# A change to a kernel

A Trainium2 kernel in Tile. Each change is traced through the code before it is run; then its result is given, and at the end why.

## The inputs

From the reference program:

~~~python
D_MODEL = 1024
BATCH = 1
SEQ = 1024
DEPTH = 1
DEC_BATCH = 8
DEC_SEQ = 4
PAST_LEN = 4096
PAGE_SIZE = 128
GDN_HEADS = 8
GDN_DK = 64
GDN_DV = 64
GDN_CONV = 4
GDN_CHUNK = 64
GDN_QK_DIM = GDN_HEADS * GDN_DK
GDN_V_DIM = GDN_HEADS * GDN_DV
GDN_CONV_DIM = 2 * GDN_QK_DIM + GDN_V_DIM
MLA_HEADS = 8
MLA_NOPE = 64
MLA_ROPE = 32
MLA_V = 64
MLA_KV_RANK = 128
MLA_Q_DIM = MLA_HEADS * (MLA_NOPE + MLA_ROPE)
ROPE_THETA = 10000.0
ATTN_Q_BLOCK = 128
MIX_WIDTH = GDN_V_DIM + MLA_HEADS * MLA_V
IN_SPLITS = (GDN_CONV_DIM, GDN_V_DIM, GDN_HEADS, GDN_HEADS, MLA_Q_DIM, MLA_KV_RANK, MLA_ROPE)
IN_DIM = sum(IN_SPLITS)
D_FF = 2816
N_MOD = 9
NORM_EPS = 1e-6
kernel_name = "hybrid_gdn_mla_macaron_adaln_step"
~~~

The reference program's inputs, by name, type and shape:

~~~text
x_prompt: float32 [1, 1024, 1024]
x_sample: float32 [8, 4, 1024]
cache_ckv: float32 [1, 320, 128, 128]
cache_krope: float32 [1, 320, 128, 32]
state_conv: float32 [1, 8, 3, 1536]
state_gdn: float32 [1, 8, 8, 64, 64]
page_table: int32 [8, 32]
c_prompt: float32 [1, 1024]
c_sample: float32 [8, 1024]
ada_w: float32 [1, 1024, 9216]
ada_b: float32 [1, 9216]
norm_ffn1: float32 [1, 1024]
ffn1_wi: float32 [1, 1024, 5632]
ffn1_wo: float32 [1, 2816, 1024]
norm_mix: float32 [1, 1024]
w_in: float32 [1, 1024, 2992]
gdn_conv_w: float32 [1, 4, 1536]
gdn_a_log: float32 [1, 8]
gdn_dt_bias: float32 [1, 8]
gdn_norm: float32 [1, 64]
mla_qn_norm: float32 [1, 64]
mla_qr_norm: float32 [1, 32]
mla_ckv_norm: float32 [1, 128]
mla_kr_norm: float32 [1, 32]
mla_kn_norm: float32 [1, 64]
mla_w_uk: float32 [1, 128, 8, 64]
mla_w_uv: float32 [1, 128, 8, 64]
w_out: float32 [1, 1024, 1024]
norm_ffn2: float32 [1, 1024]
ffn2_wi: float32 [1, 1024, 5632]
ffn2_wo: float32 [1, 2816, 1024]
~~~

## The kernel

This version passes the check below. Parts that the changes do not touch are left out, as marked.

~~~python
from contextlib import ExitStack
import numpy as np
import concourse.bass as bass
import concourse.tile as tile
from concourse import mybir
F32 = mybir.dt.float32
F32R = mybir.dt.float32r
I32 = mybir.dt.int32
AF = mybir.ActivationFunctionType
ALU = mybir.AluOpType
AX = mybir.AxisListType
PSUM = bass.MemoryType.PSUM
DRAM = bass.MemoryType.DRAM
P = 128
D = 1024
KT = D // P
NP = 1024
NSEQ = 8
NQ = 4
NS = NSEQ * NQ
NT = NP + NS
NB = 3
BW = NT // NB
NTL = 9
NMOD = 9
NROW = 1 + NSEQ
EPS = 1e-6
H = 8
PAST = 4096
CH = 2
ORDER = "k0 k1 m0 m1 m2 k2 k3 c0 I0 m3 m4 m5 F0 q0 q1 q2 q3 v0 v1 v2 v3 z0 z1 z2 z3"
PSQ = 3
# ... lines 33 to 38 stand in the diff
class Banks:
    def __init__(self, **pools):
        self.pools = pools
    def tile(self, shape, dtype, tag, name):
        return self.pools[tag].tile(shape, dtype, tag=tag, name=name)
class Kernel:
    def __init__(self, tc, ins, outs, dbg=None):
        self.tc, self.nc, self.i, self.o = tc, tc.nc, ins, outs
# ... lines 47 to 50 left out
    def pool(self, name, **kw):
        return self.ctx.enter_context(self.tc.tile_pool(reuse_waits="tile", name=name, **kw))
    def split(self, raw, shape, lo_eng=None):
# ... lines 54 to 56 left out
        nc.scalar.copy(hi, raw)
# ... lines 58 to 61 left out
    def load_cols(self, w, c0, n):
        raw = self.wraw.tile([P, KT, P], F32, tag="wraw", name="wraw")
        self.nc.sync.dma_start(out=raw[:, :, :n], in_=w[:, c0:c0 + n].rearrange("(k p) c -> p k c", p=P))
        return raw
    def load_rows(self, w, r0):
        raw = self.wraw.tile([P, D], F32, tag="wraw", name="wraw")
        self.nc.sync.dma_start(out=raw, in_=w[r0:r0 + P, :])
        return raw
    def mm3(self, out, whi, wlo, ahi, alo, first, last):
# ... lines 71 to 73 left out
        nc.tensor.matmul(out, wlo, ahi, start=False, stop=last)
# ... lines 75 to 86 left out
    def weights(self):
        e = ExitStack()
        self.wraw = e.enter_context(self.tc.tile_pool(reuse_waits="tile", name="wraw", bufs=3))
        self.wsp = e.enter_context(self.tc.tile_pool(reuse_waits="tile", name="wsp", bufs=1))
        return e
    def residents(self):
        e = ExitStack()
        xp = e.enter_context(self.tc.tile_pool(reuse_waits="tile", name="xp", bufs=1, side="right"))
# ... lines 95 to 97 left out
        return tp.tile(shape, F32, tag="r", name=name, bufs=self.rbufs)
    def segs(self, c0, n):
        out, at = [], c0
        while at < c0 + n:
            b = at // BW
            m = min((b + 1) * BW, c0 + n) - at
            out.append((b, at - b * BW, m, at - c0))
# ... lines 105 to 152 left out
    def ada(self, m0, nm, tp, ps, tag, bufs=0):
# ... lines 154 to 156 left out
        for j in range(2 * nm):
            c0 = m0 * D + j * 512
            for kp in range(4):
                raw = (tp.tile([P, 2, 512], F32, tag="adaw", name="adaw", bufs=bufs) if bufs
                       else self.wraw.tile([P, 2, 512], F32, tag="wraw", name="adaw"))
                nc.sync.dma_start(out=raw, in_=w[kp * 256:(kp + 1) * 256, c0:c0 + 512].rearrange("(k p) c -> p k c", p=P))
# ... lines 163 to 168 left out
        nc.scalar.copy(row[:np_], acc[:np_])
# ... lines 170 to 173 left out
        for j in range(2 * nm):
            m, k0 = m0 + j // 2, (j % 2) * 4
            nc.vector.tensor_tensor(out=self.modT[:, m, k0:k0 + 4, :], in0=pt[:, :, j, 0:NROW],
                                    in1=bias[:, m, k0:k0 + 4].unsqueeze(2).to_broadcast([P, 4, NROW]), op=ALU.add)
        for m in range(m0, m0 + nm):
# ... lines 179 to 188 left out
    def norm(self, mscale, mshift, tp, ps, between=None):
        nc = self.nc
        W = BW // 4
        ss = ps.tile([P, 512], F32, tag="C", name="ss")
# ... lines 193 to 211 left out
        for b in range(NB):
            x = self.xb[b]
            rb = ps.tile([P, 512], F32, tag="B" if b == 2 else "C", name="rb")
# ... lines 215 to 219 left out
            if n < BW:
# ... lines 221 to 226 left out
                nc.scalar.copy(hi[:, :, n:], t)
                nc.vector.tensor_tensor(out=lo[:, :, n:], in0=t, in1=f(hi[:, :, n:]), op=ALU.subtract)
            for k in range(KT):
# ... lines 230 to 233 left out
                if k in LOP:
                    nc.scalar.activation(t[:, :n], t[:, :n], AF.Identity, bias=sh)
                    nc.scalar.copy(hi[:, k, :n], t[:, :n])
# ... lines 237 to 241 left out
    def residual(self, b, d, m, ps, tp):
        nc = self.nc
        x = self.xb[b]
        n = BW if b < NB - 1 else BW - NS
        nc.vector.scalar_tensor_tensor(out=x[:, d, :n], in0=ps[:, :n], scalar=self.modT[:, m, d, 0:1], in1=x[:, d, :n],
                                       op0=ALU.mult, op1=ALU.add)
        if n < BW:
            t = tp.tile([P, NS], F32, tag="rt", name="rt", bufs=2)
# ... lines 250 to 256 stand in the diff
        def up(ff):
            gw = self.split(self.load_cols(wi, ff * P, P), (KT, P))
            uw = self.split(self.load_cols(wi, F + ff * P, P), (KT, P))
            res = []
            for b in range(NB):
                pg = ps.tile([P, 2, 512], F32, tag="A", name="pg")
                for g, (whi, wlo) in enumerate((gw, uw)):
                    for k in range(KT):
                        self.mm3(pg[:, g, :BW], whi[:, k, :], wlo[:, k, :], self.hhi[b][:, k, :], self.hlo[b][:, k, :], k == 0, k == KT - 1)
                    if g == 0:
                        hook(3.5)
                s = tp.tile([P, BW], F32, tag="fs", name="fs", bufs=2)
                nc.scalar.activation(s, pg[:, 0, :BW], AF.Silu)
                a = tp.tile([P, BW], F32, tag="fa", name="fa", bufs=2)
                nc.vector.tensor_tensor(out=a, in0=s, in1=pg[:, 1, :BW], op=ALU.mult)
                hl = tp.tile([P, 2, BW], F32R, tag="a", name="ahl", bufs=8)
                nc.scalar.copy(hl[:, 0], a)
                nc.vector.tensor_tensor(out=hl[:, 1], in0=a, in1=f(hl[:, 0]), op=ALU.subtract)
# ... lines 275 to 281 stand in the diff
                    po = ps.tile([P, 512], F32, tag="B", name="po")
                    for n, (ff, act) in enumerate(chunk):
                        self.mm3(po[:, :BW], ws[n][0][:, d * P:(d + 1) * P], ws[n][1][:, d * P:(d + 1) * P],
# ... lines 285 to 291 stand in the diff
        for c in chunks:
            cur = []
            for n, ff in enumerate(c):
                cur.append((ff, up(ff)))
# ... lines 296 to 305 stand in the diff
                for k in range(4):
                    nc.tensor.transpose(pt[:n, k, :], self.xb[b][:, 4 * g + k, cb:cb + n], self.ident)
                nc.vector.tensor_copy(yt[:n, 512 * g:512 * g + 512], pt[:n].rearrange("p a b -> p (a b)"))
            for r, m, p, t0 in parts:
                nc.sync.dma_start(out=self.rows_of(self.o["y_prompt"], self.o["y_sample"], p, t0, m), in_=yt[r:r + m])
    def key_tables(self, tp, ps, tag):
        nc, i = self.nc, self.i
# ... lines 313 to 331 left out
    def split_small(self, src, name, tmp, pool):
        nc = self.nc
        raw = tmp([P, 512], "sraw")
# ... lines 335 to 343 left out
    def proj_weights(self, eng=None):
# ... lines 345 to 347 left out
        m = sum(n for _, n in pieces)
        raw = self.wraw.tile([P, KT, P], F32, tag="wraw", name="wraw")
        at = 0
        for c0, n in pieces:
            nc.sync.dma_start(out=raw[:, :, at:at + n], in_=w[:, c0:c0 + n].rearrange("(k p) c -> p k c", p=P))
# ... lines 353 to 355 left out
        nc.scalar.copy(hi[:, :, :m], raw[:, :, :m])
        (eng or nc.gpsimd).tensor_tensor(out=lo[:, :, :m], in0=raw[:, :, :m], in1=f(hi[:, :, :m]), op=ALU.subtract)
        return hi, lo, m
    def proj(self, evac, ps, post=None):
        self.waiting.append((evac, post))
# ... lines 361 to 363 left out
        while self.worder and len(self.wready) < 3:
            self.wready.append(self.proj_weights())
        for b in range(NB):
            for (evac, post), (hi, lo, m) in zip(self.waiting, self.wready):
# ... lines 368 to 371 left out
                if b == NB - 1 and post is not None:
                    (self.active if n == 1 else self.held).append(post)
                if n == 1:
                    self.hook()
        del self.wready[:n]
        self.waiting = []
    def hook(self):
        done = object()
        for g in list(self.active):
            if next(g, done) is done:
                self.active.remove(g)
    def to_row(self, row):
        def evac(b, pp, m):
            self.nc.scalar.copy(row[:m, b * BW:(b + 1) * BW], pp[:m, :BW])
        return evac
    def to_tokens(self, row, m, ps, sink):
        nc = self.nc
        for t0, n, sz in ((0, 4, P), (4, 4, P), (8, 1, NS)):
            pt = ps.tile([P, 4, P], F32, tag="B", name="ptk")
            for t in range(n):
                c0 = (t0 + t) * P
                nc.tensor.transpose(pt[:sz, t, :m], row[:m, c0:c0 + sz], self.ident[:m, :m])
            sink(t0, n, sz, pt)
    def rsqrt(self, y, v, t):
        nc = self.nc
        nc.vector.tensor_scalar(y.bitcast(I32), v.bitcast(I32), -0.5, float(0x5f3759df), ALU.mult, ALU.add)
        for _ in range(3):
# ... lines 399 to 401 left out
    def pow_rs(self, out, ss, n, scale, tp, post=None, bufs=2):
# ... lines 403 to 412 left out
    def mixer_consts(self, mp, tp, ps):
# ... lines 414 to 418 left out
        self.convw = mp.tile([P, 4, 12], F32, name="convw")
        nc.vector.tensor_copy(self.convw, pt[:, 0, 0:48].rearrange("p (j m) -> p j m", m=12))
        st = tp.tile([24, 1536], F32, tag="stc", name="stc")
        nc.scalar.dma_start(out=st, in_=i["state_conv"][0].rearrange("s j c -> (s j) c"))
        self.stT = mp.tile([P, 12, 24], F32, name="stT")
        pt = ps.tile([P, 512], F32, tag="B", name="pt")
        for m in range(12):
# ... lines 426 to 431 stand in the diff
            setattr(self, nm, t)
        self.cpsel = mp.tile([P, 2, P], F32, name="cpsel")
        nc.vector.memset(self.cpsel, 0.0)
        for cp in range(2):
            nc.vector.memset(self.cpsel[cp * 64:cp * 64 + 64, cp, :], 1.0)
        self.g_q = mp.tile([P, 96], F32, name="g_q")
        for n, nm, d in ((0, "mla_qn_norm", 64), (64, "mla_qr_norm", 32)):
            nc.scalar.dma_start(out=self.g_q[:, n:n + d], in_=i[nm][0].rearrange("(o n) -> o n", o=1).to_broadcast([P, d]))
        self.g_ckv = self.bcast_load(mp, i["mla_ckv_norm"][0], P, "g_ckv")
        self.g_kr = self.bcast_load(mp, i["mla_kr_norm"][0], 32, "g_kr")
        self.g_kn = self.bcast_load(mp, i["mla_kn_norm"][0], 64, "g_kn")
        self.g_alog = self.bcast_load(mp, i["gdn_a_log"][0], H, "g_alog")
        self.g_dt = self.bcast_load(mp, i["gdn_dt_bias"][0], H, "g_dt")
    def gates(self, row, mp, tp, ps):
        nc = self.nc
        tb = mp.tile([P, NTL, 48], F32, name="tb")
# ... lines 448 to 453 left out
        sh = [P, NTL, H]
        new = lambda name: mp.tile(sh, F32, name=name)
# ... lines 456 to 478 left out
        al = mp.tile([P, H], F32, name="al")
# ... lines 480 to 488 left out
        self.gc = mp.tile([P, 8, H], F32, name="gc")
# ... lines 490 to 492 left out
        self.egc = mp.tile([P, 8, H], F32, name="egc")
# ... lines 494 to 496 left out
        self.ekd = mp.tile([P, 8, H], F32, name="ekd")
        nc.scalar.activation(self.ekd.rearrange("p t h -> p (t h)"), kd, AF.Exp)
        self.begc = mp.tile([P, 8, H], F32, name="begc")
        nc.vector.tensor_tensor(out=self.begc, in0=self.egc, in1=self.beta[:, 0:8, :], op=ALU.mult)
        self.eglS = mp.tile([P, 8, 2, 4], F32, name="eglS")
# ... lines 502 to 505 left out
        pb = ps.tile([P, 512], F32, tag="B", name="pb")
        bt = self.beta[:, 0:8, :].rearrange("p t h -> p (t h)")
        for cp in range(2):
            q = slice(cp * 64, cp * 64 + 64)
            nc.tensor.matmul(pb[q, 0:64], bt[q, :], self.ident[q, q], start=True, stop=True)
        nc.vector.tensor_copy(self.bi, pb[:, 0:64])
        nc.vector.tensor_copy(self.betaK, self.beta[:, 0:8, :])
        self.alpha = mp.tile([NS, H], F32, name="alpha")
# ... lines 514 to 516 left out
    def decay(self, m, mp, tp, ps):
# ... lines 518 to 542 left out
    def conv(self, m, tp, ps, post):
        nc = self.nc
        W = NP + 3 + 7 * NSEQ
        raw = self.r(tp, [P, W], "raw")
        sraw = raw[:, NP + 3:].rearrange("p (s r) -> p s r", r=7)
        def evac(b, pp, mm):
            n = BW if b < NB - 1 else BW - NS
            nc.scalar.copy(raw[:, 3 + b * BW:3 + b * BW + n], pp[:, :n])
            if n < BW:
                nc.scalar.copy(sraw[:, :, 3:7], pp[:, n:BW].rearrange("p (s q) -> p s q", q=NQ))
        self.proj(evac, ps, post(raw))
    def taps(self, m, raw, tp):
# ... lines 555 to 562 stand in the diff
        n = W - 3
        nc.scalar.activation(y[:, :n], raw[:, 0:n], AF.Copy, scale=self.convw[:, 0, m:m + 1])
        for j in range(1, 4):
            nc.vector.scalar_tensor_tensor(out=y[:, :n], in0=raw[:, j:j + n], scalar=self.convw[:, j, m:m + 1], in1=y[:, :n],
                                           op0=ALU.mult, op1=ALU.add)
        nc.scalar.activation(raw[:, :NP], y[:, :NP], AF.Silu)
        nc.scalar.activation(raw[:, NP:NT].rearrange("p (s q) -> p s q", q=NQ), y[:, NP + 3:W].rearrange("p (s r) -> p s r", r=7)[:, :, 0:4], AF.Silu)
        return raw, y
    def tok_l2(self, yt, post, tp, ps):
        nc = self.nc
        tok = self.r(tp, [P, NTL, 2, 64], "tok")
        ss = tp.tile([P, NTL * 2], F32, tag="tss", name="tss", bufs=2)
        nc.gpsimd.memset(ss[:, 16:18], 1.0)
        def sink(t0, n, sz, pt):
# ... lines 577 to 580 left out
            nc.scalar.copy(tok[:sz, t0:t0 + n].rearrange("p t r d -> p t (r d)"), pv)
        self.to_tokens(yt, P, ps, sink)
        rs = tp.tile([P, NTL * 2], F32, tag="trs", name="trs", bufs=2)
        self.pow_rs(rs, ss, NTL * 2, 1.0, tp, post)
# ... lines 585 to 594 left out
    def channels(self, tok, ps, out):
        nc = self.nc
        for g in range(2):
# ... lines 598 to 600 left out
            nc.scalar.copy(out[:, 512 * g:512 * (g + 1)], pt)
    def pair_products(self, lT, rT, dm, ps):
        nc = self.nc
        for r in range(2):
            pk = ps.tile([P, 8, 64], F32, tag="B", name="pk")
            q = slice(r * 64, r * 64 + 64)
            for t in range(8):
                for cp in range(2):
                    c0 = t * P + cp * 64
                    nc.tensor.matmul(pk[cp * 64:cp * 64 + 64, t, :], lT[q, c0:c0 + 64], rT[q, c0:c0 + 64], start=True, stop=True)
# ... lines 611 to 616 left out
    def dram(self):
        dp = self.pool("dram", bufs=1, space=DRAM)
# ... lines 619 to 622 left out
        self.qr_d = t("qr_d", [NTL, P, 768])
        self.v_d = t("v_d", [8, P, 512])
        self.a_d = t("a_d", [P, 8, H, 64])
        self.t_d = t("t_d", [P, 2, 32, 32])
        self.tn_d = t("tn_d", [P, 32, 32])
        self.smp_d = t("smp_d", [3, NQ, NSEQ, 512])
        self.smps_d = t("smps_d", [2, NQ, NSEQ, H])
        self.smpo_d = t("smpo_d", [NQ, NSEQ, 512])
        self.z_d = t("z_d", [4, P, NT])
# ... lines 632 to 646 stand in the diff
        dm = self.load_dm(m, tp)
        yield
        a = self.pair_products(kT, kT, dm, ps)
# ... lines 650 to 663 stand in the diff
        self.nc.sync.dma_start(out=kT, in_=self.kT_d[m])
        dm = self.load_dm(m, tp)
        yield
        self.channels(qd, ps, yt)
        self.nc.sync.dma_start(out=self.qd_d[m], in_=yt[:, :NP])
        yield
        self.to_dram(self.qk_d, m, self.pair_products(kT, qT, dm, ps))
    def load_dm(self, m, tp):
        dm = self.r(tp, [P, 8, 2, 64], "dml")
        self.nc.sync.dma_start(out=dm.rearrange("p t r i -> p (t r i)"), in_=self.dm_d[m])
        return dm
# ... lines 675 to 681 stand in the diff
                for r in range(2):
                    nc.vector.tensor_tensor(out=tok[:, t0:t0 + n, r, :], in0=pt[:, 0:n, r * 64:r * 64 + 64],
                                            in1=self.beta[:, t0:t0 + n, 2 * m + r].unsqueeze(2).to_broadcast([P, n, 64]), op=ALU.mult)
            else:
                nc.vector.tensor_copy(tok[:sz, 8].rearrange("p r d -> p (r d)"), pt[:sz, 0, :])
        self.to_tokens(yt, P, ps, sink)
        self.to_dram(self.vb_d, m, tok[:, 0:8])
        self.smp_out(2, m, tok)
    def invert(self, tp, rp):
        nc = self.nc
        M = tp.tile([P, 2, 32, 32], F32, name="M")
        low = self.r(rp, [P, 32, 32], "low")
        nc.sync.dma_start(out=low.rearrange("p a b -> p (a b)"), in_=self.i["k_low"].to_broadcast([P, 1024]))
        for b in range(2):
            for cp in range(2):
                r = cp * 64 + b * 32
                with nc.allow_non_contiguous_dma(reason="rows of 32 words"):
                    nc.sync.dma_start(out=M[cp * 64:cp * 64 + 64, b], in_=self.a_d[r:r + 32, :, :, b * 32:b * 32 + 32].rearrange("j t h i -> (t h) j i"))
        yield
        nc.gpsimd.tensor_tensor(out=M, in0=M, in1=self.bi.rearrange("p (b i) -> p b i", b=2).unsqueeze(2).to_broadcast([P, 2, 32, 32]), op=ALU.mult)
        yield
        yield
        for b in range(2):
            nc.gpsimd.memset(M[:, b].rearrange("p c i -> p (c i)")[:, 0::33], 1.0)
        for j in range(31):
            n, w = 31 - j, j + 1
            sh = [P, 2, n, w]
            t = tp.tile([P, 2 * n * w], F32, tag="inv", name="inv", bufs=1)
            tv = t.rearrange("p (b i c) -> p b i c", b=2, c=w)
            nc.vector.tensor_tensor(out=tv, in0=M[:, :, j, 0:w].unsqueeze(2).to_broadcast(sh), in1=M[:, :, j, j + 1:].unsqueeze(3).to_broadcast(sh), op=ALU.mult)
            nc.vector.tensor_tensor(out=M[:, :, j + 1:, 0:w], in0=M[:, :, j + 1:, 0:w], in1=tv, op=ALU.subtract)
            yield
        for b in range(2):
            X = self.r(rp, [P, 32, 32], "X")
            nc.gpsimd.tensor_tensor(out=X, in0=M[:, b].rearrange("p i c -> p c i"), in1=low.rearrange("p i c -> p c i"), op=ALU.mult)
            nc.sync.dma_start(out=self.t_d[:, b], in_=X)
            yield
        X = self.r(rp, [P, 32, 32], "X")
        nc.gpsimd.tensor_tensor(out=X, in0=M[:, 0], in1=low, op=ALU.mult)
        nc.sync.dma_start(out=self.tn_d, in_=X)
        yield
    def rope(self, r, n, out, tp, t0=0):
# ... lines 724 to 754 left out
        self.proj(self.to_row(row), ps, self.mla_q_post(m, row, tp, ps))
    def mla_q_post(self, m, row, tp, ps):
        nc = self.nc
        yield
        tok = self.r(tp, [P, NTL, P], "mqt")
        def sink(t0, n, sz, pt):
            nc.scalar.copy(tok[:sz, t0:t0 + n, :], pt[:sz, 0:n, :])
        self.to_tokens(row, P, ps, sink)
        nc.sync.dma_start(out=self.qr_d[0:8, :, m * P:(m + 1) * P].rearrange("t p c -> p t c"), in_=tok[:, 0:8])
        nc.sync.dma_start(out=self.qr_d[8, :NS, m * P:(m + 1) * P], in_=tok[:NS, 8])
    def mla_q_finish(self, t, rp, tp):
        nc = self.nc
        sz = P if t < 8 else NS
        q = self.r(rp, [P, 1, H, 96], "mq")
        if sz < P:
            nc.vector.memset(q, 0.0)
        qf = q.rearrange("p t h d -> p (t h d)")
        nc.sync.dma_start(out=qf[:sz], in_=self.qr_d[t, :sz])
        sq = self.r(rp, [P, H, 96], "mqs")
        nc.scalar.activation(sq, q[:, 0], AF.Square)
        ss = tp.tile([P, 3, 2, H], F32, tag="hs2", name="hs2", bufs=2)
        for n, (d0, d1) in enumerate(((0, 64), (64, 96))):
            nc.vector.tensor_reduce(out=ss[:, 0, n], in_=sq[:, :, d0:d1], axis=AX.X, op=ALU.add)
            nc.vector.tensor_scalar(ss[:, 0, n], ss[:, 0, n], 1.0 / (d1 - d0), EPS, ALU.mult, ALU.add)
        yield
        self.rsqrt(*(ss[:, n].rearrange("p a h -> p (a h)") for n in (1, 0, 2)))
        for n, (d0, d1) in enumerate(((0, 64), (64, 96))):
            nc.vector.tensor_tensor(out=q[:, 0, :, d0:d1], in0=q[:, 0, :, d0:d1], in1=ss[:, 1, n].unsqueeze(2).to_broadcast([P, H, d1 - d0]), op=ALU.mult)
        nc.gpsimd.tensor_tensor(out=q[:, 0], in0=q[:, 0], in1=self.g_q.unsqueeze(1).to_broadcast([P, H, 96]), op=ALU.mult)
        yield
        self.rope(q[:, :, :, 64:96], H, q[:, :, :, 64:96], tp, t)
        if sz == P:
            nc.sync.dma_start(out=self.qc_d[t], in_=qf)
        else:
            nc.gpsimd.tensor_copy(self.qs, q[:NS, 0])
        yield
    def mla_c(self, tp, mp, ps, rp):
        nc, o = self.nc, self.o
        row = self.r(rp, [P, NT], "ckr")
        self.proj(self.to_row(row), ps, self.mla_c_post(row, tp, mp, ps, rp))
    def mla_c_post(self, row, tp, mp, ps, rp):
        nc, o = self.nc, self.o
        yield
        c = self.r(rp, [P, NTL, 1, P], "ctok")
        nc.vector.memset(c[:, 8], 0.0)
        def sink(t0, n, sz, pt):
            nc.scalar.copy(c[:sz, t0:t0 + n, 0, :], pt[:sz, 0:n, :])
# ... lines 802 to 810 left out
        for t0, n, sz in ((0, 4, P), (4, 4, P), (8, 1, NS)):
# ... lines 812 to 815 left out
            nc.scalar.copy(self.cTh[:, t0 * P:t0 * P + w], pt[:, :w])
            nc.vector.tensor_tensor(out=self.cTl[:, t0 * P:t0 * P + w], in0=pt[:, :w], in1=f(self.cTh[:, t0 * P:t0 * P + w]), op=ALU.subtract)
            if t0 == 8:
                nc.scalar.copy(self.csT, pt[:, :NS])
# ... lines 820 to 822 left out
        self.kr = mp.tile([P, NTL, 1, 32], F32, name="kr")
# ... lines 824 to 828 left out
        for t in range(NTL):
# ... lines 830 to 841 left out
            if sz < P:
                nc.gpsimd.tensor_copy(self.rsn, rs[:NS])
                continue
# ... lines 845 to 847 left out
            nc.scalar.copy(v, pv)
# ... lines 849 to 852 left out
            nc.gpsimd.tensor_copy(kc[:, :, 64:96], self.kr[:, t, :, :].to_broadcast([P, H, 32]))
            nc.sync.dma_start(out=self.kc_d[t], in_=kc.rearrange("p h d -> p (h d)"))
    def proj_z(self, m, tp, ps):
        nc = self.nc
        zt = self.r(tp, [P, NT], "zt")
        self.proj(lambda b, pp, mm: nc.scalar.activation(zt[:, b * BW:(b + 1) * BW], pp[:, :BW], AF.Silu), ps)
        nc.sync.dma_start(out=self.z_d[m], in_=zt)
    def mixer_start(self):
        self.rbufs = 9
        self.wready, self.active, self.held = [], [], []
        self.waiting, self.together_n = [], 3
        first = {"k": 512, "q": 0, "v": 1024, "c": 2832, "m": 2064, "z": 1536}
        self.worder = [[(2048, 16), (2960, 32)]] + [[(first[t[0]] + int(t[1]) * P, P)] for t in ORDER.split() if t[0] in first]
        while len(self.wready) < 3:
            self.wready.append(self.proj_weights(WENG and self.nc.vector))
    def mixer_in(self):
        nc, tc = self.nc, self.tc
        order = ORDER.split()
        c = self.keep
        self.eglK = c.tile([P, 17, 4], F32, name="eglK")
        self.bi = c.tile([P, 64], F32, name="bi")
        self.betaK = c.tile([P, 8, H], F32, name="betaK")
        self.qs = c.tile([NS, H, 96], F32, name="qs")
        self.cs = c.tile([NS, P], F32, name="cs")
# ... lines 877 to 883 stand in the diff
                if t[0] == "k":
                    self.conv(4 + m, tp, ps, lambda raw: self.gdn_k(m, raw, tp, ps))
                elif t[0] == "q":
                    self.conv(m, tp, ps, lambda raw: self.gdn_q(m, raw, tp, ps))
                elif t[0] == "v":
                    self.conv(8 + m, tp, ps, lambda raw: self.gdn_v(m, raw, tp, ps))
                elif t[0] == "c":
                    self.mla_c(ml, mp, ps, tp)
                elif t[0] == "m":
                    self.mla_q(m, tp, ps)
                elif t[0] == "z":
                    self.proj_z(m, tp, ps)
                elif t[0] == "I":
                    self.active.append(self.invert(ml, tp))
                elif t[0] == "F":
                    self.active.append(self.in_turn([self.mla_q_finish(t, tp, ml) for t in range(NTL)]))
            with tc.tile_pool(reuse_waits="tile", name="tw0", bufs=1) as t0:
                row = self.r(tp, [P, NT], "bakr")
                self.proj(self.to_row(row), ps)
                start(order.pop(0), None)
                start(order.pop(0), None)
                self.mixer_consts(mp, t0, ps)
                self.active.append(self.in_turn([self.gates(row, mp, t0, ps)] + [self.decay(m, mp, tp, ps) for m in range(2)]))
                while order[0][0] == "m":
                    start(order.pop(0), None)
                while self.active:
                    self.hook()
            self.active = [self.in_turn([self.decay(m, mp, tp, ps) for m in range(2, 4)])] + self.held
            with tc.tile_pool(reuse_waits="tile", name="ml", bufs=1) as ml:
                self.wuv = self.split_small(self.i["mla_w_uv"][0].rearrange("r h d -> r (h d)"), "wuv", lambda s, nm: self.r(tp, s, nm), ml)
                for t in order:
# ... lines 915 to 918 left out
                        self.conv(m, tp, ps, lambda raw: self.gdn_q(m, raw, tp, ps))
                    elif t[0] == "v":
                        self.conv(8 + m, tp, ps, lambda raw: self.gdn_v(m, raw, tp, ps))
                    elif t[0] == "c":
                        self.mla_c(ml, mp, ps, tp)
                    elif t[0] == "m":
                        self.mla_q(m, tp, ps)
                    elif t[0] == "z":
                        self.proj_z(m, tp, ps)
                    elif t[0] == "I":
                        self.active.append(self.invert(ml, tp))
                    elif t[0] == "S":
                        self.active.append(self.gdn_sample(tp))
                    elif t[0] == "F":
                        self.active.append(self.in_turn([self.mla_q_finish(t, tp, ml) for t in range(NTL)]))
                nc.vector.tensor_copy(self.eglK[0:64, 0:16, :], self.eglS[0:64].rearrange("p t c q -> p (t c) q"))
                nc.vector.tensor_copy(self.eglK[64:P, 1:17, :], self.eglS[64:P].rearrange("p t c q -> p (t c) q"))
                while self.active:
                    self.hook()
                for g in range(3):
                    pt = ps.tile([P, 4, P], F32, tag="B", name="pnc")
                    for m in range(4):
                        nc.tensor.transpose(pt[:27, m, :], self.ncv[:, 4 * g + m, :], self.ident)
                    nv = self.r(tp, [27, 512], "ncvo")
                    nc.vector.tensor_copy(nv, pt[:27].rearrange("p m c -> p (m c)"))
# ... lines 944 to 949 stand in the diff
    def mix_tiles(self):
        self.mix = [self.hp.tile([P, KT, BW], F32, tag=f"hi{b}", name=f"mix{b}") for b in range(NB)]
    def mix_at(self, k, rows, c0, n):
        return [(self.mix[b][rows, k, cb:cb + m], off, m) for b, cb, m, off in self.segs(c0, n)]
    def mix_split(self, b, tp):
        nc = self.nc
        m = self.mix[b]
# ... lines 957 to 961 left out
        for k in range(0, KT, 2):
            nc.scalar.copy(hi[:, k:k + 2], m[:, k:k + 2])
            nc.vector.tensor_tensor(out=lo[:, k:k + 2], in0=m[:, k:k + 2], in1=f(hi[:, k:k + 2]), op=ALU.subtract)
        return hi, lo
    def gdn_out(self, o, sz, c0, tp, ps, tag):
# ... lines 967 to 981 left out
        nc.sync.dma_start(out=zt[:, :, :sz], in_=self.z_d[:, :, c0:c0 + sz].rearrange("m p c -> p m c"))
        for v, off, n in self.mix_at(slice(0, 4), slice(0, P), c0, sz):
            nc.vector.scalar_tensor_tensor(out=v, in0=pt[:, :, off:off + n], scalar=self.g_gdn, in1=zt[:, :, off:off + n], op0=ALU.mult, op1=ALU.mult)
    def scan_gen(self, tp, ps, tag):
        nc = self.nc
        S = tp.tile([P, 4, 64], F32, tag="S", name="S0", bufs=2)
# ... lines 988 to 990 left out
        def prep(T):
# ... lines 992 to 995 left out
            us = tp.tile([P, H, 32], F32, tag="sU", name="sU", bufs=1)
# ... lines 997 to 1006 left out
            for cp in range(2):
# ... lines 1008 to 1011 left out
                nc.vector.scalar_tensor_tensor(out=us[r1], in0=pU[r1], scalar=-1.0, in1=self.betaK[r1, T, :].unsqueeze(2).to_broadcast([32, H, 32]), op0=ALU.mult, op1=ALU.mult)
                for h in range(H):
                    nc.tensor.matmul(pV[r0, h, :], us[r1, h, :], tt[r1, h, 32:64], start=True, stop=True)
                nc.scalar.copy(tt[r0, :, 32:64], pV[r0])
# ... lines 1016 to 1021 left out
            for cp in range(2):
# ... lines 1023 to 1025 left out
                nc.scalar.copy(d["w"][:, cp], pw)
# ... lines 1027 to 1030 left out
            for cp in range(2):
                for hp in range(2):
# ... lines 1033 to 1035 left out
                    nc.scalar.copy(st[s][half(cp)], pu[half(cp)].rearrange("p (q r) d -> p q r d", r=2)[:, :, hp, :])
# ... lines 1037 to 1039 left out
        for s in range(17):
# ... lines 1041 to 1053 left out
            last = S
            S = tp.tile([P, 4, 64], F32, tag="S", name="S", bufs=2)
            srows = allp or half(act[0][0])
            if not allp:
                other = half(1 - act[0][0])
                nc.vector.tensor_copy(S[other], last[other])
            nc.vector.tensor_tensor(out=S[srows], in0=last[srows], in1=self.eglK[srows, s, :].unsqueeze(2).to_broadcast([srows.stop - srows.start, 4, 64]), op=ALU.mult)
# ... lines 1061 to 1068 left out
            for hp, n in act:
                d, cp = ds[n // 2], n % 2
                for q in range(4):
                    nc.tensor.matmul(po[half(cp), q, :], d["qd"][half(hp), q, cp * 64:cp * 64 + 64], last[half(hp), q, :], start=True, stop=True)
            for hp, n in act:
                nc.scalar.copy(ds[n // 2]["o"][half(n % 2), :, hp, :], po[half(n % 2)])
# ... lines 1075 to 1090 left out
    def gdn_sample(self, tp, ps, tag):
# ... lines 1092 to 1110 left out
        def sums(out):
            n = 32
            while n > 1:
# ... lines 1114 to 1118 left out
        for t in range(NQ):
# ... lines 1120 to 1125 left out
            yield from sums(vp)
# ... lines 1127 to 1135 left out
            yield from sums(o[:, t, :])
# ... lines 1137 to 1144 left out
    def mla_prompt_gen(self, tp, ps):
# ... lines 1146 to 1156 left out
        for r in range(2):
            for g in range(2):
                cs = slice(512 * g, 512 * g + 512)
                nc.scalar.copy(qk[r]["khi"][96:104, cs], one[96:104])
                nc.scalar.copy(qk[r]["klo"][96:104, cs], zero[96:104])
# ... lines 1162 to 1164 left out
        def prep(h):
# ... lines 1166 to 1174 left out
            for n in ("q", "k"):
                hi, lo = T[n + "hi"], T[n + "lo"]
                for g in range(2):
# ... lines 1178 to 1181 left out
                    nc.scalar.copy(hi[:96, cs], pt[:96])
# ... lines 1183 to 1185 left out
            for qi in range(8):
                qc = slice(qi * P, qi * P + P)
                for c in range(0, qi + 1, 4):
# ... lines 1189 to 1196 left out
                    if qi == 5 and c == 0:
                        nc.scalar.copy(vhi[:, :, o], v)
# ... lines 1199 to 1203 left out
            for g in range(2):
# ... lines 1205 to 1208 left out
                nc.scalar.copy(T["qhi"][96:104, cs], t[96:104])
                nc.vector.tensor_tensor(out=T["qlo"][96:104, cs], in0=t[96:104], in1=f(T["qhi"][96:104, cs]), op=ALU.subtract)
            yield
        late, done, pas = [], [], {}
        def pv(h, qc, k, off, hi, lo):
            vhi, vlo = va[h % 2]
            if k == 0:
                pas[h, qc] = ps.tile([P, 512], F32, tag="V", name="pa")
            last = k == ORDER[qc][-1]
            self.mm3(pas[h, qc][:, off:], vhi[:, k], vlo[:, k], hi[:, off:], lo[:, off:], k == 0, last)
            if last:
                raw = tp.tile([P, 512], F32, tag="rc", name="rc", bufs=2)
                nc.scalar.copy(raw, pas.pop((h, qc)))
                done.append([2, h, qc, raw])
        def finish(h, qc, raw):
# ... lines 1224 to 1229 left out
            pb = ps.tile([P, 512], F32, tag="B", name="pb")
            for t in range(4):
                nc.tensor.matmul(pb[rows, t * P:t * P + P], rl[:, t:t + 1].to_broadcast([P, 64]), self.ident, start=True, stop=True)
            for v, o, n in self.mix_at(4 + h // 2, rows, qc * 512, 512):
                nc.vector.tensor_tensor(out=v, in0=pb[rows, o:o + n], in1=raw[rows, o:o + n], op=ALU.mult)
        def behind(lag):
            if len(late) > lag:
                pv(*late.pop(0))
            for d in list(done):
                d[0] -= 1
                if d[0] < 0:
                    finish(*d[1:])
                    done.remove(d)
        ORDER = ((0, 3, 2, 1), (0, 7, 6, 5, 1, 2, 3, 4))
        def products(h):
            T = qk[h % 2]
            for qc in range(2):
                for k in ORDER[qc]:
# ... lines 1248 to 1258 left out
                    nc.scalar.copy(hi[:, off:], pf[:, off:])
                    nc.gpsimd.tensor_tensor(out=lo[:, off:], in0=pf[:, off:], in1=f(hi[:, off:]), op=ALU.subtract)
                    late.append((h, qc, k, off, hi, lo))
                    behind(2)
                    yield
        for _ in prep(0):
            yield
        for h in range(H):
            nxt = prep(h + 1) if h + 1 < H else iter(())
            for _ in products(h):
                for _ in range(2):
                    next(nxt, None)
                yield
            for _ in nxt:
                yield
        while late or done:
            behind(0)
            yield
    def sample_gen(self, tp, ps):
# ... lines 1278 to 1280 left out
        B = lambda shape, name: ps.tile(shape, F32, tag="B", name=name)
# ... lines 1282 to 1288 left out
        def fetch():
# ... lines 1290 to 1292 left out
            if c % 2 == 0:
                krs.append(T([P, 16, 32], "krh", tag="krh", bufs=3))
            pieces.append(T([P, 8 * P], "ck", tag="ck", bufs=NBUF))
# ... lines 1296 to 1310 left out
        for g in range(2):
            pt = B([P, 512], "pwk")
            for h in range(4):
                c0 = (4 * g + h) * 64
                nc.tensor.transpose(pt[:64, h * P:(h + 1) * P], wuk[:, c0:c0 + 64], self.ident)
            nc.vector.tensor_copy(wukT[:, 4 * g:4 * g + 4, :], pt[:64].rearrange("p (h r) -> p h r", h=4))
            yield
        pa = B([P, H, NSEQ, NQ], "pqa")
        for h in range(H):
            nc.tensor.matmul(pa[:, h].rearrange("p s q -> p (s q)"), wukT[:, h, :], qsT[0:64, h, :], start=True, stop=True)
        qah, qal = (tp.tile([P, NSEQ, H, NQ], F32R, name=n) for n in ("qah", "qal"))
        qabs = T([P, NSEQ, H, NQ], "qabs", tag="sc", bufs=1)
        nc.vector.tensor_copy(qabs, pa.rearrange("p h s q -> p s h q"))
# ... lines 1324 to 1366 left out
        for _ in range(NBUF):
# ... lines 1368 to 1371 left out
        def half(s, g, pS, ss):
# ... lines 1373 to 1377 left out
            nc.scalar.copy(rx.rearrange("p j (a q) -> p (j a) q", q=NQ), rs.unsqueeze(2).to_broadcast([P, P, NQ]))
# ... lines 1379 to 1383 left out
            nc.scalar.copy(kT, pK)
# ... lines 1385 to 1391 left out
            nc.scalar.copy(sc, pR)
# ... lines 1393 to 1398 left out
            if g == 1:
                yield from soft(s)
        def soft(s):
# ... lines 1402 to 1410 left out
            for g in range(2):
# ... lines 1412 to 1414 left out
                nc.scalar.copy(pr[:, g].rearrange("p j m a -> p (j m a)"), pt)
# ... lines 1416 to 1424 left out
            for _ in range(4):
# ... lines 1426 to 1431 left out
        prev = None
        for n in range(8 * NSEQ + 1):
            cur = None
            if n < 8 * NSEQ:
                while len(pieces) <= n // 4 * 2 + 1:
# ... lines 1437 to 1444 left out
                nc.scalar.copy(hi, pt)
# ... lines 1446 to 1449 left out
            if prev is not None:
                pn, phi, plo = prev
# ... lines 1452 to 1468 left out
                if m == 3:
                    beside.append(half(s, g, pS, ss))
            prev = cur
        while beside:
# ... lines 1473 to 1525 left out
    def together(self, gens, filler):
        gens = [[0.0, *g] for g in gens]
        fill = [0.0, *filler]
        while gens:
            for g in [fill] + gens:
                g[0] += g[2]
                while g[0] >= 1:
# ... lines 1533 to 1536 left out
    def mixer_heads(self):
        nc, tc, i = self.nc, self.tc, self.i
        self.mix_tiles()
        with tc.tile_pool(reuse_waits="tile", name="mc", bufs=1) as mc:
# ... lines 1541 to 1554 left out
            with tc.tile_pool(reuse_waits="tile", name="sq", bufs=1, side="right") as sq, tc.tile_pool(reuse_waits="tile", name="psq", bufs=PSQ, space=PSUM) as pq:
                smp = self.sample_gen(sq, pq)
                with tc.tile_pool(reuse_waits="tile", name="mpp", bufs=1) as mp, tc.tile_pool(reuse_waits="tile", name="psm", bufs=1, space=PSUM) as ps:
                    with tc.manual_schedule(engines={mybir.EngineType.Pool}):
                        self.together([(self.mla_prompt_gen(mp, ps), 1)], (smp, RATIO[0]))
                with tc.tile_pool(reuse_waits="tile", name="sc", bufs=1) as sp, tc.tile_pool(reuse_waits="tile", name="pss", bufs=7 - PSQ, space=PSUM) as ps:
                    with tc.manual_schedule(engines={mybir.EngineType.Pool}):
                        self.together([(self.scan_gen(sp, ps, "S"), 1), (self.gdn_sample(sp, ps, "S"), RATIO[2])], (smp, RATIO[1]))
                    for _ in smp:
                        pass
    def mixer_out(self, tp, ps, after):
        wo = self.i["w_out"][0]
# ... lines 1567 to 1572 left out
        load = lambda d: self.split(self.load_cols(wo, d * P, P), (KT, P))
# ... lines 1574 to 1581 left out
        after()
def _consts():
# ... lines 1584 to 1595 left out
    d["k_rope"] = e(np.concatenate([np.cos(ang), np.sin(ang)], 1).reshape(NTL, P, 32).transpose(1, 0, 2))
    return d
def body(tc, ins, outs):
    k = Kernel(tc, ins, outs)
    nc = tc.nc
    with k.ctx:
        k.setup()
        k.dram()
        def run(gen):
            for _ in gen:
                pass
        with k.weights():
            with k.residents():
                with tc.tile_pool(reuse_waits="tile", name="ps1", bufs=2, space=PSUM) as ps, \
                        tc.tile_pool(reuse_waits="tile", name="tn", bufs=1, side="right") as tn:
                    with tc.tile_pool(reuse_waits="tile", name="t0", bufs=1) as tp:
                        def modulation():
                            k.key_tables(tp, ps, "C")
                            run(k.ada(0, 2, tp, ps, "C", 7))
                        k.load_x(ps, "C")
                        k.small_vectors(tp, ps, "C")
                        k.norm(1, 0, tn, ps, modulation)
                    with tc.tile_pool(reuse_waits="tile", name="t1", bufs=1) as tp, tc.tile_pool(reuse_waits="tile", name="tk", bufs=1) as tk:
                        def background():
                            yield from k.ada(2, 1, tk, ps, "C")
                            for m in (3, 5, 7):
                                yield from k.ada(m, 2, tk, ps, "C")
                        bg, credit = background(), [0.0]
                        def hook(us):
                            credit[0] += us
                            while credit[0] > 0:
                                next(bg, None)
                                credit[0] -= 1.85
                        def after():
                            run(bg)
# ... lines 1631 to 1637 stand in the diff
        k.mixer_heads()
        with k.weights(), k.residents():
            for b in range(NB):
# ... lines 1641 to 1647 stand in the diff
        "norm_ffn2", "ffn2_wi", "ffn2_wo"]
_OUTS = {"y_prompt": (1, NP, D), "y_sample": (NSEQ, NQ, D), "new_ckv_prompt": (1, 1, NP, P), "new_krope_prompt": (1, 1, NP, 32),
         "new_conv_prompt": (1, 1, 3, 1536), "new_gdn_prompt": (1, 1, H, 64, 64), "new_ckv_sample": (1, NSEQ, NQ, P),
         "new_krope_sample": (1, NSEQ, NQ, 32), "new_conv_sample": (1, NSEQ, 3, 1536), "new_gdn_sample": (1, NSEQ, H, 64, 64)}
def kernel(**inputs):
    import concourse.bacc as bacc
    from concourse.bass_utils import run_bass_kernel_spmd
    nc = bacc.Bacc("TRN2", target_bir_lowering=False, num_devices=1)
    arrays, ins, outs = {}, {}, {}
    given = {n: np.ascontiguousarray(inputs[n]) for n in _INS}
    given.update(_consts())
    for n, a in given.items():
        arrays[n] = a
        ins[n] = nc.dram_tensor(n, a.shape, mybir.dt.from_np(a.dtype), kind="ExternalInput").ap()
    for n, shape in _OUTS.items():
        outs[n] = nc.dram_tensor(n, shape, F32, kind="ExternalOutput").ap()
    with tile.TileContext(nc) as tc:
        body(tc, ins, outs)
    r = run_bass_kernel_spmd(nc, [arrays], core_ids=[0])
    return tuple(r.results[0][n] for n in _OUTS)
~~~

## The check

Each version is built for the chip and then run in the instruction-level simulator with its race detector on. The run must end, and the outputs must be finite and agree with the reference within bounds. A version can fail by a data race, a semaphore race, a deadlock, NaN or inf, wrong values, a read of memory that it has not written, or a refusal by the build. The simulator fills memory that was never written with NaN and refuses most reads of bytes that still belong to an earlier tile. Tile gives a tile its slot at its first write; tiles of one tag take their slots in the order in which the code first writes them, while other ready work may be reordered; a deadlock over slots is found when the kernel is built. The race detector takes semaphore waits and drains, with what follows from them, as order. Queue order serves between TensorE's matmuls and transposes, except in the row-tile case below; on another engine it does not order a compute instruction's write after an earlier compute instruction's read, whatever the distance. It also counts as data races, when nothing orders them, two engines on one PSUM bank and 32-partition quadrant, reads included; two matmuls from different row tiles of one tiling mode into one bank and quadrant; and two Pool instructions in which different Q7 cores both read or both write the same 16 partitions, the cores being counted from each operand's start partition. A wait on an engine's compute instruction covers its earlier compute instructions. Most reads of SBUF or PSUM bytes last written under another tensor's name are refused, padding included.

## Change 1, to the kernel above

~~~diff
--- before.py
+++ after.py
@@ -33,6 +33,7 @@
 ADDP = 2
 WENG = 0
 LOP = (1, 3, 5, 7)
+LAG = (2, 2, 2)
 RATIO = (1.2, 6.0, 1.2)
 def f(ap):
     return ap.bitcast(F32)
@@ -250,7 +251,7 @@
             nc.vector.tensor_tensor(out=t.rearrange("p (s q) -> p s q", q=NQ), in0=ps[:, n:BW].rearrange("p (s q) -> p s q", q=NQ),
                                     in1=self.modT[:, m, d, 1:].unsqueeze(2).to_broadcast([P, NSEQ, NQ]), op=ALU.mult)
             nc.vector.tensor_tensor(out=x[:, d, n:], in0=x[:, d, n:], in1=t, op=ALU.add)
-    def ffn(self, wi, wo, mgate, tp, ps, after, hook=lambda us: None):
+    def ffn(self, wi, wo, mgate, tp, ps, hook=lambda us: None, after=None, each=None):
         nc = self.nc
         nf = wo.shape[0] // P
         F = wo.shape[0]
@@ -275,7 +276,7 @@
                 res.append(hl)
                 hook(3.5)
             return res
-        def down(chunk, after=None):
+        def down(chunk, last=False):
             ws = [self.split(self.load_rows(wo, ff * P), (D,)) for ff, _ in chunk]
             for b in range(NB):
                 for d in range(KT):
@@ -285,7 +286,9 @@
                                  act[b][:, 0], act[b][:, 1], n == 0, n == len(chunk) - 1)
                     self.residual(b, d, mgate, po, tp)
                     hook(0.45 * len(chunk))
-            if after:
+                if last and each:
+                    each(b)
+            if last and after:
                 after()
         chunks = [list(range(c, min(c + CH, nf))) for c in range(0, nf, CH)]
         prev = None
@@ -296,10 +299,12 @@
                 if n == 0 and prev is not None:
                     down(prev)
             prev = cur
-        down(prev, after)
-    def store_y(self, tp, ps, tag):
+        down(prev, True)
+    def store_y(self, ps, tag, block):
         nc = self.nc
         for b, cb, n, parts in self.tok_tiles():
+            if b != block:
+                continue
             yt = self.wraw.tile([P, D], F32, tag="wraw", name="yt")
             for g in range(2):
                 pt = ps.tile([P, 4, P], F32, tag=tag, name="pt")
@@ -426,6 +431,8 @@
             nc.tensor.transpose(pt[:, m * 24:(m + 1) * 24], st[:, m * P:(m + 1) * P], self.ident[:24, :24])
         nc.vector.tensor_copy(self.stT, pt[:, 0:288].rearrange("p (m r) -> p m r", r=24))
         self.ncv = mp.tile([P, 12, 27], F32, name="ncv")
+        self.zero3 = mp.tile([P, 3], F32, name="zero3")
+        nc.vector.memset(self.zero3, 0.0)
         for nm, shape in (("k_lcum", [P, P]), ("k_ball", [P, P]), ("k_lm", [P, 64]), ("k_rope", [P, NTL, 32])):
             t = mp.tile(shape, F32, name=nm)
             nc.scalar.dma_start(out=t, in_=i[nm])
@@ -555,8 +562,8 @@
         nc = self.nc
         W = NP + 3 + 7 * NSEQ
         sraw = raw[:, NP + 3:].rearrange("p (s r) -> p s r", r=7)
-        nc.gpsimd.memset(raw[:, 0:3], 0.0)
-        nc.gpsimd.tensor_copy(sraw[:, :, 0:3], self.stT[:, m, :].rearrange("p (s j) -> p s j", j=3))
+        nc.scalar.copy(raw[:, 0:3], self.zero3)
+        nc.scalar.copy(sraw[:, :, 0:3], self.stT[:, m, :].rearrange("p (s j) -> p s j", j=3))
         nc.gpsimd.tensor_copy(self.ncv[:, m, 0:3], raw[:, NP:NP + 3])
         nc.gpsimd.tensor_copy(self.ncv[:, m, 3:27].rearrange("p (s j) -> p s j", j=3), sraw[:, :, 4:7])
         y = self.r(tp, [P, NTL * P], "cy")
@@ -632,15 +639,15 @@
         self.qc_d, self.kc_d = (t(n, [8, P, 768]) for n in ("qc_d", "kc_d"))
     def gdn_k(self, m, raw, tp, ps):
         yt, y = self.taps(4 + m, raw, tp)
-        yield
+        yield from self.wait(LAG[0])
         l2 = self.tok_l2(yt, None, tp, ps)
         tok = next(l2)
-        yield
+        yield from self.wait(LAG[1])
         next(l2, None)
         self.to_dram(self.kbe_d, m, self.scaled(tok, self.begc, m, y))
         self.to_dram(self.kd_d, m, self.scaled(tok, self.ekd, m, yt))
         self.smp_out(1, m, tok)
-        yield
+        yield from self.wait(LAG[2])
         kT = self.r(tp, [P, NP], "kT")
         self.channels(tok, ps, kT)
         self.nc.sync.dma_start(out=self.kT_d[m], in_=kT)
@@ -650,14 +657,14 @@
         self.nc.sync.dma_start(out=self.a_d[:, :, 2 * m:2 * m + 2, :], in_=a)
     def gdn_q(self, m, raw, tp, ps):
         yt, y = self.taps(m, raw, tp)
-        yield
+        yield from self.wait(LAG[0])
         l2 = self.tok_l2(yt, 64 ** -0.5, tp, ps)
         tok = next(l2)
-        yield
+        yield from self.wait(LAG[1])
         next(l2, None)
         self.smp_out(0, m, tok)
         qd = self.scaled(tok, self.egc, m, y)
-        yield
+        yield from self.wait(LAG[2])
         qT = self.r(tp, [P, NP], "qT")
         self.channels(tok, ps, qT)
         kT = self.r(tp, [P, NP], "kT")
@@ -675,7 +682,7 @@
     def gdn_v(self, m, raw, tp, ps):
         nc = self.nc
         yt, y = self.taps(8 + m, raw, tp)
-        yield
+        yield from self.wait(LAG[0])
         tok = y.rearrange("p (t r d) -> p t r d", r=2, d=64)
         def sink(t0, n, sz, pt):
             if t0 < 8:
@@ -877,7 +884,7 @@
         self.krs = c.tile([NS, 32], F32, name="krs")
         self.csT = c.tile([P, NS], F32, name="csT")
         self.rsn = c.tile([NS, H], F32, name="rsn")
-        with tc.tile_pool(reuse_waits="tile", name="pswb", bufs=4, space=PSUM) as pb, tc.tile_pool(reuse_waits="tile", name="pswa", bufs=4, space=PSUM) as pa, tc.tile_pool(reuse_waits="tile", name="mw", bufs=1) as mp, tc.tile_pool(reuse_waits="tile", name="tw", bufs=1) as tp:
+        with tc.tile_pool(reuse_waits="tile", name="pswa", bufs=4, space=PSUM) as pa, tc.tile_pool(reuse_waits="tile", name="pswb", bufs=4, space=PSUM) as pb, tc.tile_pool(reuse_waits="tile", name="mw", bufs=1) as mp, tc.tile_pool(reuse_waits="tile", name="tw", bufs=1) as tp:
             ps = Banks(A=pa, B=pb)
             def start(t, ml):
                 m = int(t[1])
@@ -944,6 +951,9 @@
                     cs = slice(512 * g, 512 * g + 512)
                     nc.sync.dma_start(out=self.o["new_conv_prompt"][0, 0][:, cs], in_=nv[0:3])
                     nc.sync.dma_start(out=self.o["new_conv_sample"][0].rearrange("s j c -> (s j) c")[:, cs], in_=nv[3:27])
+    def wait(self, n):
+        for _ in range(n):
+            yield
     def in_turn(self, gens):
         for g in gens:
             yield from g
@@ -1631,7 +1641,7 @@
                             k.norm(4, 3, tn, ps, k.mixer_start)
                             for b in range(NB):
                                 nc.sync.dma_start(out=k.x_d[b], in_=k.xb[b].rearrange("p k t -> p (k t)"))
-                        k.ffn(ins["ffn1_wi"][0], ins["ffn1_wo"][0], 2, tp, ps, after, hook)
+                        k.ffn(ins["ffn1_wi"][0], ins["ffn1_wo"][0], 2, tp, ps, hook, after)
             k.keep = k.ctx.enter_context(tc.tile_pool(reuse_waits="tile", name="keep", bufs=1, side="right"))
             with tc.manual_schedule(engines={mybir.EngineType.Pool}):
                 k.mixer_in()
@@ -1641,7 +1651,7 @@
                 nc.sync.dma_start(out=k.xb[b].rearrange("p k t -> p (k t)"), in_=k.x_d[b])
             with tc.tile_pool(reuse_waits="tile", name="ps2", bufs=2, space=PSUM) as ps, tc.tile_pool(reuse_waits="tile", name="t2", bufs=1) as tp:
                 k.mixer_out(tp, ps, lambda: k.norm(7, 6, tp, ps))
-                k.ffn(ins["ffn2_wi"][0], ins["ffn2_wo"][0], 8, tp, ps, lambda: k.store_y(tp, ps, "C"))
+                k.ffn(ins["ffn2_wi"][0], ins["ffn2_wo"][0], 8, tp, ps, each=lambda b: k.store_y(ps, "C", b))
 _INS = ["x_prompt", "x_sample", "cache_ckv", "cache_krope", "state_conv", "state_gdn", "page_table", "c_prompt", "c_sample",
         "ada_w", "ada_b", "norm_ffn1", "ffn1_wi", "ffn1_wo", "norm_mix", "w_in", "gdn_conv_w", "gdn_a_log", "gdn_dt_bias", "gdn_norm",
         "mla_qn_norm", "mla_qr_norm", "mla_ckv_norm", "mla_kr_norm", "mla_kn_norm", "mla_w_uk", "mla_w_uv", "w_out",
~~~

### Trace

1. The diff, in order.
 - `LAG = (2, 2, 2)` is a new constant.
 - `ffn` gets new argument order, an `each(b)` call inside `down`, and a `last` flag for the last chunk.
 - `store_y` handles one block per call, with tag "wraw" and PSUM tag "C".
 - `mixer_consts` adds `zero3`, a [P, 3] fp32 SBUF tile, memset by VectorE.
 - `taps` moves two small writes into `raw` from Pool to ScalarE.
 - `gdn_k`, `gdn_q` and `gdn_v` replace single yields by `self.wait(LAG[...])`, touching tag "r" lifetimes and the emission time of writes to DRAM scratch.
 - The two four-bank PSUM pools `pswa` and `pswb` are opened in the other order.
 - `wait(n)` yields n times.
 - Both `ffn` calls are adapted.

2. `ffn` arguments. The first call passes `tp, ps, hook, after`, which matches `hook=..., after=None`. The second passes `each=lambda b: ...`. Only `down(prev, True)` sets `last`, so `down(prev)` in the chunk loop no longer reaches either callback. `after()` still runs once, after the last block. Signatures agree.

3. `store_y` per block. Does `each(b)` read `xb[b]` before its last residual? `each(b)` sits after the d loop of block b, so all eight `self.residual(b, d, ...)` calls for that block have been emitted. Calls with b = 0, 1, 2 together cover each entry of `tok_tiles` once. Its "wraw" tiles come after all of this chunk's row loads, which are made at the top of `down`. Tag "C" is a separate PSUM tag from "B". This closes.

4. `zero3`. Its writer is `nc.vector.memset(self.zero3, 0.0)` in `mixer_consts`. The first `taps` is in a `gdn_k` generator. k0 and k1 are started before `mixer_consts`, and that same generator already reads `convw` and `stT`, made in that function. Their posts go to `held`, which joins `active` after the `while self.active` drain. The bytes are therefore written first.

5. The ScalarE copies. Both are fp32, SBUF to SBUF, legal for ScalarE. `raw[:, 0:3]` and `sraw[:, :, 0:3]` are disjoint from the columns `evac` writes: 3 onward, and 3:7 of each sample group. The later Pool `ncv` reads take `raw[:, NP:NP + 3]` and `sraw[:, :, 4:7]`, from `evac`. The taps read `raw` after both copies, and Tile tracks those dependences across engines. Nothing is left unwritten here.

6. PSUM order. Four banks plus four banks remain eight, `Banks(A=pa, B=pb)` keeps the names, and both pools close together. The swap only moves which bank serves which tag.

7. Tag "r". Does the lag need more than nine live slots? For q-projections a generator now makes steps at hooks 1 (y), 3 (tok), 7 (qT, kT, dm), 9 (products), with three hooks per projection. When generator i does step 7, it comes to hold raw, y, qT, kT, dm after tok's last read; i+1 holds raw, y, tok; i+2 holds raw, which makes nine. The following y would be a tenth. Yet step 8 of generator i, `self.channels(qd, ps, yt)`, needs no new "r" tile and frees raw and y; it may be reordered ahead. This count gives pressure, not a cycle shown in the printed lines.

8. Order of DRAM scratch writes. Who reads what these generators write? `gdn_k` ends with `dma_start(out=self.a_d[:, :, 2 * m:2 * m + 2, :], in_=a)`, so k3 alone writes heads 6 and 7. `invert` reads `self.a_d[r:r + 32, :, :, b * 32:b * 32 + 32]`, all eight heads, before its first `yield`. So k3's last step must be emitted before invert's first.

9. Hook times from ORDER, which the diff keeps: `k2 k3 c0 I0 m3 m4 m5 F0`. The grouping lines 361 to 363 are omitted. In this phase posts must enter `active`, because `held` was already consumed by `+ self.held`; that append needs `n == 1`, and `n == 1` also gives one hook per block, three per projection. Let k3's hooks be t = 0, 1, 2. Its post is appended at b = 2 just before the hook, so its step 1 is at t = 2. c0 has t = 3, 4, 5. "I" only appends `invert`; its first step is the next hook, m3 block 0, at t = 6.

10. Before the change, `gdn_k`'s steps were: taps (t = 2), `tok_l2` (3), scaled (4), kT with `load_dm` (5), `pair_products` and the `a_d` write (6). At t = 6 `hook` walks `list(self.active)` in order, and k3 stands ahead of `invert`. The write was emitted just before the read, in the same hook.

11. After the change. Each `wait(2)` gives two yields: taps at t = 2, `tok_l2` at 4, scaled at 6, kT and `load_dm` at 8, then one plain `yield`, and the `a_d` write at t = 9, in m4 block 0. `invert` still runs its first step at t = 6. Its four M loads are emitted three hooks before k3 writes heads 6 and 7.

12. Could k2 be late too? k2 starts at t = -1, so its write falls at t = 6, ahead of `invert` in the list: safe. Only m = 3 is late.

13. Could Tile turn the order round? It records dependences from the order of the code, so a write traced later becomes a write after the read. The M loads wait for the writes to heads 0 to 5 and find heads 6 and 7 of `a_d` unwritten. No other printed write to `a_d` exists, and the omitted lines of `dram` allocate scratch by `t(...)`. Tile itself adds no semaphore wait that orders the read after a write that is not yet traced.

14. Consequence. The (t, h) rows for h = 6, 7 become partitions of M, then pass through the 31 elimination trips into `t_d` and `tn_d`. Left unstopped, that is NaN in the scan; the unwritten read comes before it.

15. Weighing. The early `a_d` read is fixed by trace order and happens on every schedule. The "r" pressure in step 7 is only possible trouble. The forecast is a read of never-written DRAM scratch, with NaN as its later form.

Verdict before the run: it reads memory that it has not written, or goes out of bounds (chance of passing: 5 in 100).

### Result

The version produced NaN or inf.

~~~text
NonfiniteError: a_d_80 has 16384 nan elements, 25%
~~~

## Trying a fix

Steps 8 to 13 found it. One M load covers 32 × 8 × 8 × 32 = 65536 elements of `a_d`; heads 6 and 7 are 16384, the message's 25%. The repair must trace `invert` after k3's write; moving `I0` in `ORDER` does so and keeps `LAG`.

~~~diff
--- before.py
+++ after.py
@@ -29,5 +29,5 @@
 PAST = 4096
 CH = 2
-ORDER = "k0 k1 m0 m1 m2 k2 k3 c0 I0 m3 m4 m5 F0 q0 q1 q2 q3 v0 v1 v2 v3 z0 z1 z2 z3"
+ORDER = "k0 k1 m0 m1 m2 k2 k3 c0 m3 m4 I0 m5 F0 q0 q1 q2 q3 v0 v1 v2 v3 z0 z1 z2 z3"
 PSQ = 3
 ADDP = 2
~~~

On step 9's clock `invert` now starts at t = 12, after k3's write at t = 9, so its loads wait for all eight heads. `worder` skips `I0`, so the weights keep their order. `low` holds its "r" slot until t = 48 instead of 42, past v3's last step, and the build already accepted it beside the q generators. A slot deadlock or a later hidden fault remains possible, but unlikely. Chance of passing: 86 in 100.

The patched version passed the check.

The run confirms that the `I0` move lets the check pass with `LAG` kept; the patched version was not run on a chip. It cures the fault: the `a_d` loads now depend on all four writes. It gives up six hooks of `invert`'s head start; after m3 would have sufficed by list order, untried. Order still rests on hook counts, also for `F0`, which reads `qr_d` with no guard.

## Why change 1 failed

The rule comes from the code: a generator's instructions are traced when `hook` advances it, so Tile gives a read stepped earlier no dependence on a write stepped later.

Before the change, single yields put k3's write in the same hook as `invert`'s first step, and k3 stood ahead of `invert` in `active`.

A run on a chip would be harmed: the loads fetch whatever the scratch held, and tracing places the write after the read.

The trace in hindsight. Steps 9 to 11 decided it, and their hooks hold on a recount, as do the old write in step 10 and k2's write in step 12. The cause held, but the forecast missed the form: steps 14 and 15 and the verdict expected a refused unwritten read first and NaN only later, whereas the check reported the NaN in `a_d` itself.

Step 9 rested on omitted lines 361 to 363 for the grouping, and step 13 on omitted `dram` lines. The count of NaN elements fits both: two heads of eight were missing in one load, as expected if k2 was in time, k3 was late and nothing else had filled `a_d`; it does not name the heads. The slot doubt of step 7 stopped neither build, and the patched version passed with `LAG` unchanged. Step 7's count of nine is too low: it leaves out `low`, whose "r" slot in the same pool `invert` keeps from its first step to t = 42. With `dm` the order of the code asks for at least ten, and the following y for an eleventh; the builds show that no deadlock came of it. Step 2's "no longer" is also wrong: `down(prev)` in the chunk loop passed no `after` before the change either.

To carry over. When a change alters how many yields a generator makes, recount the hook at which each write that another generator reads, to DRAM scratch or to a tile, is traced against the hook of that read, and within one hook compare their places in `active`, because the reader need not have moved with it.
